# A change to a kernel

A Trainium2 kernel in raw Bass. Each change is traced through the code before it is run; then its result is given, and at the end why.

## The inputs

From the reference program:

~~~python
D_MODEL = 1024
BATCH = 1
SEQ = 256
DEPTH = 1
HEAD_DIM = 64
ROT_DIM = HEAD_DIM // 4
ROPE_THETA = 500000.0
NORM_EPS = 1e-6
NEG_INF = -1e30
BIG = 1e30
A_HEADS = 8
A_BLOCK = 256
A_TOPK = 3
A_QBLOCK = 64
B_HEADS = 8
B_KV_HEADS = 2
B_GROUP = B_HEADS // B_KV_HEADS
CMP_LEN = 32
CMP_STRIDE = 16
CMP_HIDDEN = 256
SLC_BLOCK = 64
SLC_TOPN = 16
WINDOW = 512
B_QBLOCK = 64
PEER_HEADS = 8
PEER_NKEYS = 128
PEER_N = PEER_NKEYS * PEER_NKEYS
PEER_QDIM = 256
PEER_HALF = PEER_QDIM // 2
PEER_TOPK = 16
PEER_CHUNK = 128
A_WIDTH = A_HEADS * HEAD_DIM
B_WIDTH = B_HEADS * HEAD_DIM
B_KV_WIDTH = B_KV_HEADS * HEAD_DIM
N_BRANCH = 2
IN_COLS = 3 * A_WIDTH + B_WIDTH + 6 * B_KV_WIDTH + 3 * B_HEADS + N_BRANCH * D_MODEL
DEPTH_2 = 2
N_MIXERS = 2
N_ATTN_LAYERS = (DEPTH_2 + 1) // 2
N_POOL_LAYERS = DEPTH_2 // 2
GRID_W = 64
EPS = 1e-6
N_HEADS = D_MODEL // HEAD_DIM
N_KV_HEADS = 4
GQA_GROUP = N_HEADS // N_KV_HEADS
Q_BLOCK = 128
ROPE_THETA_2 = 10000.0
ROPE_PAIRS = HEAD_DIM // 4
def setup_inputs(seed=0):
    out = dict(first_inputs(seed))
    for name, value in second_inputs(seed + 1).items():
        if name != "x":
            out[name + "_2"] = value
    return out
def setup_inputs(seed=0):
    import zlib
    import numpy as np
    out = dict(_drawn_inputs(seed))
    spreads = {}
    factors = {'b_merge': 2.994,
     'a_q_g': 4.592,
     'a_k_g': 3.921,
     'b_q_g': 3.898,
     'b_kc_g': 6.066,
     'b_ks_g': 5.519,
     'b_kw_g': 5.397,
     'cmp_pos_k': 4.72,
     'cmp_k_b1': 8.0,
     'cmp_k_b2': 8.0,
     'cmp_v_b1': 5.614,
     'cmp_v_b2': 3.386,
     'attn_norm_2': 4.946,
     'attn_q_gain_2': 8.0,
     'attn_k_gain_2': 7.574,
     'xattn_norm_2': 7.773,
     'mem_norm_2': 5.405,
     'ffn_conv_b_2': 3.004}
    for name, (base, spread) in spreads.items():
        noise = np.random.default_rng([zlib.crc32(name.encode()), seed]).standard_normal(out[name].shape)
        drawn = base * np.exp(spread * noise) if base else spread * noise
        out[name] = __import__('jax').numpy.asarray(drawn.astype(out[name].dtype))
    for name, factor in factors.items():
        out[name] = (out[name] * factor).astype(out[name].dtype)
    return out
~~~

## The kernel

This version passes the check below. Parts that the changes do not touch are left out, as marked.

~~~python
from contextlib import ExitStack
import numpy as np
import concourse.bass as bass
from concourse import mybir
F32 = mybir.dt.float32
F32R = mybir.dt.float32r
U32 = mybir.dt.uint32
BF16 = mybir.dt.bfloat16
ALU = mybir.AluOpType
ACT = mybir.ActivationFunctionType
AXX = mybir.AxisListType.X
P = 128
S = 256
T = S // P
D = 1024
KD = D // P
HD = 64
# ... lines 18 to 29 left out
PEER_HEADS, NKEYS, TOPK = 8, 128, 16
# ... lines 31 to 37 left out
GRID_W = 64
UNIT_COLS = 1024
ROT = 16
RAW = 8
NSPLIT = 4
# ... lines 43 to 64 left out
UNIT = {name: n for n, name in enumerate(UNITS)}
CHOICE = UNIT[("xk", 0, 0)]
# ... lines 67 to 69 left out
FIRST2 = UNIT[("xk", 1, 0)]
PRELOAD = 96
# ... lines 72 to 81 stand in the diff
GATES_BEHIND = {("scores", 0): (0, 3), ("scores", 1): (3, 4), ("turns", 1): (4, 5), ("scores", 3): (5, 6), ("turns", 3): (6, 7),
# ... lines 83 to 86 left out
def bank_groups():
# ... lines 88 to 100 left out
    out += [(("pq", g), "a") for g in range(3)]
# ... lines 102 to 107 stand in the diff
    for i in range(DEPTH2):
# ... lines 109 to 119 left out
GROUPS = bank_groups()
GROUP = {name: q for q, (name, _) in enumerate(GROUPS)}
RING = 4
def freed(q):
    who = GROUPS[q][1]
    return who, sum(1 for _, w in GROUPS[:q + 1] if w == who)
FILLED = {"attn": 0, "ffn0": 1, "x1": 3}
NORMS = ["norm1", "mem", "norm2", "attn", "x0", "ffn0", "pool", "x1", "ffn1", "final"]
TURNS = ["norm1", "mem0", "norm2", "mem1", "attn", "x0", "ffn0", "x1", "ffn1"]
GAINS_OF = TURNS + ["pool"]
BY_FACTORS = ("norm1", "norm2", "ffn1")
FIRST_TURN = {0: (0, 0), 1: (1, 0), 2: (2, 0), 6: (2, 1), 3: (3, 0), 7: (3, 1), 4: (6, 0), 5: (7, 0)}
FIRST_SIGNALS = {0: 1, 1: 2, 2: 3, 6: 3, 3: 4, 7: 4, 4: 5, 5: 6}
IN_HALVES = 2
SPREAD = ("norm2", "ffn1")
# ... lines 135 to 139 left out
    def __init__(self, at=0):
        self.at = at
# ... lines 142 to 145 left out
IDENT, EPSC, GAINS, IOTA = SM.take(P), SM.take(1), SM.take(len(GAINS_OF) * KD), SM.take(NKEYS)
# ... lines 147 to 154 left out
def block_stack(nc: bass.Bass, x, mem, weights, expert_u, expert_v, small, layer1, band, wide_gains, out):
    with ExitStack() as ctx:
        def sb(name, shape, dt=F32):
            return ctx.enter_context(nc.sbuf_tensor(name, shape, dt))
        def sem(name):
            return ctx.enter_context(nc.semaphore(name))
# ... lines 161 to 163 left out
        HT_room = sb("HT", [P, 2 * KD * S + 128], F32R)
        wsplit = sb("wsplit", [P, NSPLIT, 2, UNIT_COLS], F32R)
        root_table = stat[:, 10:11]
# ... lines 167 to 172 stand in the diff
            at = HT_BEGINS.get(name, 0)
            return HT_room[:, at:at + 2 * KD * S].rearrange("p (b k s) -> p b k s", b=2, k=KD)
        HT = HT_at("norm1")
        ident = smalls[:, IDENT]
        iota = smalls[:, IOTA]
# ... lines 178 to 183 left out
        def tensor(scope, name, *dims, dt=F32):
            return scope.enter_context(nc.sbuf_tensor(name, [P, *dims], dt))
        def area(t, cols, *dims, dt=None):
            v = t[:, cols.take(int(np.prod(dims)))]
            if dt is not None:
                v = v.bitcast(dt)
            names = " ".join(f"d{i}" for i in range(len(dims)))
            sizes = {f"d{i}": d for i, d in enumerate(dims)}
            return v.rearrange(f"p ({names}) -> p {names}", **sizes) if len(dims) > 1 else v
        def f32(ap):
            return ap.bitcast(F32)
# ... lines 195 to 217 left out
        c.at = 20 * S
        rtmp1 = area(attn1, c, 2, T, 8, ROT)
        c.at = 20 * S
# ... lines 221 to 225 left out
        c.at = 20 * S + 2048
# ... lines 227 to 259 left out
        pick = tensor(choice, "pick", 16 * S + T * PEER_HEADS * 2 * NKEYS + 6500)
# ... lines 261 to 263 left out
        srep = area(pick, c, 2, NKEYS)
# ... lines 265 to 268 left out
        tv = area(pick, c, T, PEER_HEADS, TOPK)
        ti = area(pick, c, T, PEER_HEADS, TOPK, dt=U32)
        tab = area(pick, c, 2, T * PEER_HEADS * TOPK, dt=U32)
        ptab = area(pick, c, 4 * T * PEER_HEADS * TOPK // 2, dt=BF16).rearrange("p (a t k h) -> p a t k h", a=4, t=T, k=TOPK)
        at16 = area(pick, c, T * PEER_HEADS * TOPK, dt=BF16).rearrange("p (s n) -> p s n", s=2)
# ... lines 274 to 295 stand in the diff
        H2 = tensor(second, "H2", T, D)
        inner = ExitStack()
# ... lines 298 to 333 left out
            return head_block(n, NORMED, projq, sq1, hstat1)
# ... lines 335 to 342 stand in the diff
                return raw0[:, slot, :] if slot < 4 else raw1a[:, slot - 4, :]
            return raw1b[:, slot, :] if slot < 4 else raw0[:, slot - 4, :]
# ... lines 345 to 347 left out
        w_landed = [sem(f"w_landed{s}") for s in range(RAW)]
        w_hi, w_freed = sem("w_hi_made"), sem("w_freed")
        w_lo_up0 = sem("w_lo_of_first_up_by_pool")
        w_lo_key1 = sem("w_lo_of_second_key_by_pool")
        w_lo_out, w_lo_cmp = sem("w_lo_out_by_vector"), sem("w_lo_odd_of_compression_by_vector")
# ... lines 353 to 365 stand in the diff
        bank_full = sem("bank_full")
        bank_freed = {"a": sem("bank_freed_by_scalar"), "d": sem("bank_freed_by_vector")}
        norm_half = sem("norm_half")
        warm_made, first_turned = sem("warm_tile_made"), sem("first_turned")
        half_hi, half_lo = sem("first_half_of_unit_hi"), sem("first_half_of_unit_lo")
        norm_sq, norm_root, norm_h, norm_t = sem("norm_sq"), sem("norm_root"), sem("norm_h"), sem("norm_t")
        norm_a, norm_d = sem("norm_hi_by_scalar"), sem("norm_lo_by_vector")
# ... lines 373 to 381 left out
        last_gate_full, cmp_value = sem("last_gate_full"), sem("cmp_value")
# ... lines 383 to 388 stand in the diff
        a_w, a_v = sem("a_weighted"), sem("a_times_v")
# ... lines 390 to 395 left out
        def bank(name):
            return PS[4 + GROUP[name] % RING]
        def wait_full(eng, name):
            eng.wait_ge(bank_full, sum(1 for n, _ in GROUPS[:GROUP[name] + 1] if n[0] not in ("ya", "yb", "y2", "pt2", "yx", "xvb", "held", "mt") and n != ("mg", 7)))
        def wait_freed(eng, name):
            who, count = freed(GROUP[name])
            if who == "x":
                eng.wait_ge(xvb_out[name[1]], 1)
            elif who == "n":
                eng.wait_ge(norm_d, KD * TURNS.index("mem0") + 2 * (name[1] + 1))
            elif who == "m":
                eng.wait_ge(last_gate_made, 4)
            elif who == "t":
                eng.wait_ge(t_out, JOBS["self"] + 2 * (name[1] + 1))
            else:
                eng.wait_ge(bank_freed[who], count)
# ... lines 412 to 415 left out
        def lo_made(u):
# ... lines 417 to 433 left out
            return w_lo_even, u // 2 + 1 - (1 if u > UP0 else 0) - (0 if u < CHOICE else (FIRST2 - CHOICE) // 2)
        def wait_expert_slot(eng, u):
            if u - FIRST2 < 3:
# ... lines 437 to 449 stand in the diff
                "win": lambda: ("win", at[0], 3), "qkv": lambda: ("qkv", at[0], 3), "xv1": lambda: ("xv1", at[0], 3), "mg": lambda: ("mg", 2 * at[0] + 1),
# ... lines 451 to 456 left out
        def units_of_turn(name):
            first = {"norm1": ("win", 0, 0), "norm2": ("wq", 0), "attn": ("qkv", 0, 0), "x": ("xq",), "ffn": ("ffu",)}
            key = first.get(name) or first.get(name[:-1])
# ... lines 460 to 462 left out
        def turned_chunk(name, c):
            b, half = (c % 4, c // 4) if name in SPREAD else (c // 2, c % 2)
# ... lines 465 to 467 left out
        def first_chunk(c):
            b, half = FIRST_TURN[c]
# ... lines 470 to 473 left out
        def tok(t):
            return slice(t * P, (t + 1) * P)
# ... lines 476 to 552 left out
        def _(sp):
            def load(n, u):
                sp.dma_start(sb_raw(u), weights[n]).then_inc(w_landed[u % RAW], 16)
            def load_turns(n0, n1):
                with sp.Fori(n0 // RAW, n1 // RAW) as i:
                    for s in range(RAW):
                        made, count = lo_made(n0 + s - RAW)
                        sp.wait_ge(made, i * (RAW // 2) + (count - n0 // 2))
                        load(i * RAW + s, n0 + s)
            def load_units(u0, u1):
# ... lines 563 to 576 stand in the diff
                load(u, u)
            sp.dma_start(smalls[:, SMALL1:], small[:, SMALL1:]).then_inc(in_more, 16)
# ... lines 579 to 639 stand in the diff
                    sp.dma_start(X2[:, n - 4, :], park[0][:, (n - 4) * D:(n - 3) * D]).then_inc(in_x2, 16)
                elif n < 10:
# ... lines 642 to 648 stand in the diff
            for t in range(T):
                sp.wait_ge(v_parked[t], 16)
            load_units(n, n + RAW)
            sp.dma_start(kv_in[:, :, :], park[1:3].rearrange("w p d -> p w d")).then_inc(in_kv, 16)
# ... lines 653 to 655 left out
            sp.wait_ge(k_parked, 32)
# ... lines 657 to 667 left out
        def _(pe):
            state = {"frees": 0}
            def mm(out, lhsT, rhs, start, stop, **kw):
                ins = pe.matmul(out, lhsT, rhs, start=start, stop=stop, **kw)
                if state["frees"]:
                    ins.then_inc(w_freed, 1)
                    state["frees"] = 0
                return ins
# ... lines 676 to 690 left out
            def tiles_of(w, **sizes):
                return lambda part: w(part).rearrange("p (k n) -> p k n", **sizes)
            def open_bank(name):
                q = GROUP[name]
                if q >= RING:
                    wait_freed(pe, GROUPS[q - RING][0])
                return PS[4 + q % RING]
# ... lines 698 to 1133 left out
            for m in range(8):
# ... lines 1135 to 1144 left out
                elif hp < 3:
# ... lines 1146 to 1148 left out
                    ins.then_inc(bank_full, 1)
                if t == 1:
                    feature_groups(("pq",), ("wq",), queries_behind(hp), HT)
            feature_tile(open_bank(("xk", 0, 0))[:, S:2 * S], ("xk", 0, 1), memT).then_inc(bank_full, 1)
            feature_groups(("xk", 0), ("xk", 0), range(1, 4), memT)
            wide("xv0", ("xv", 0), memT, KD, lambda k: None)
            turn_by_banks(memN, lambda n: pe.wait_ge(wide_out, 4 * WIDE.index("xv0") + n + 1))
# ... lines 1156 to 1179 stand in the diff
                        ins = mm3(PS[4 + 2 * t + h][:, :], lambda a: wexp[:, s % 2, a, tok(t)],
                                  lambda b: wsplit[:, s, b, h * 512:(h + 1) * 512], start, stop, skip_group_check=True)
                        if stop:
                            ins.then_inc(wide_done, 1)
# ... lines 1184 to 1202 stand in the diff
                    open_bank(("xk", 1, g))
                b = bank(("xk", 1, g))
# ... lines 1205 to 1208 left out
                if c == 1:
                    ins.then_inc(bank_full, 1)
            pe.wait_ge(wide_out, 4 * WIDE.index("peer") + GROUP["xk", 1, 0] % RING + 1)
# ... lines 1212 to 1284 left out
        def _(pool):
            def lo_turn(i, n0, slots):
                for s in slots:
                    pool.wait_ge(w_hi, i * RAW + (s + 1))
# ... lines 1289 to 1295 stand in the diff
                for w in range(2):
# ... lines 1297 to 1303 left out
            for u in range(UP0, UP2):
                pool.wait_ge(w_hi, u + 1)
                pool.tensor_tensor(wsplit[:, u % NSPLIT, 1, :], sb_raw(u), f32(wsplit[:, u % NSPLIT, 0, :]),
# ... lines 1307 to 1330 stand in the diff
                               f32(wsplit[:, (FIRST2 + 1) % NSPLIT, 0, :]), ALU.subtract).then_inc(lo_made(FIRST2 + 1)[0], 1)
        @block.scalar
        def _(act):
            split, limit, halves = [0], [FIRST2], [0]
            def split_to(u1):
                for u in range(split[0], min(u1, limit[0])):
                    act.wait_ge(w_landed[u % RAW], 16 * (u // RAW + 1))
# ... lines 1338 to 1405 left out
            def copy_bank(name, dst, width=512, rows=P, scale=1.0):
                full(name)
                src = bank(name)[0:rows, 0:width]
                if len(dst.shape) == 3:
                    src = src.rearrange("p (a b) -> p a b", a=dst.shape[1])
                act.activation(dst, src, ACT.Copy, scale=scale).then_inc(bank_freed["a"], 1)
# ... lines 1412 to 1576 left out
            act.activation(kout[:, 1, :], bank(("xk", 0, 0))[:, S:2 * S], ACT.Copy).then_inc(bank_freed["a"], 1)
            for g in range(1, 4):
                copy_bank(("xk", 0, g), kout[:, 2 * g:2 * g + 2, :])
# ... lines 1580 to 1641 stand in the diff
            split_to(FIRST2 + 4)
# ... lines 1643 to 1645 left out
            act.dma_start(park[3][:, 0:512], kout2[:, 0:2, :].rearrange("p k s -> p (k s)")).then_inc(k_parked, 16)
# ... lines 1647 to 1724 left out
        def _(dve):
# ... lines 1726 to 1736 left out
            def link(ins):
                ins.then_inc(chain, 1)
                links[0] += 1
                dve.wait_ge(chain, links[0])
# ... lines 1741 to 1792 left out
            def copy_bank(name, dst, src):
                full(name)
                dve.tensor_copy(dst, src).then_inc(bank_freed["d"], 1)
# ... lines 1796 to 2110 left out
            def by_rank(ap):
                return ap.rearrange("p t h k -> p t k h")
# ... lines 2113 to 2134 left out
            def pick():
# ... lines 2136 to 2146 left out
                for s in range(2):
                    half = slice(s * T * P, (s + 1) * T * P)
# ... lines 2149 to 2151 left out
            def top16(values, spare, v, ix):
                link(dve.max(v[:, 0:8], values))
                dve.max_index(ix[:, 0:8], v[:, 0:8], values)
                link(dve.match_replace(spare, v[:, 0:8], values, LOW))
# ... lines 2156 to 2164 stand in the diff
                for h in range(2 * (m // 2), 2 * (m // 2) + 2):
# ... lines 2166 to 2179 left out
            dve.tensor_tensor(tv[:, :, :, :], tv[:, :, :, :], gsum[:, 0, :, :].unsqueeze(3).to_broadcast([P, T, 8, TOPK]),
                              ALU.subtract).then_inc(gate_less, 1)
            norm_out("mem1", memT)
            pick_positions()
            pick()
# ... lines 2185 to 2243 stand in the diff
            for t in range(T):
                for h in range(2):
                    wait_wide_done(dve, "peer", t, h)
                    o = X2[:, t, h * 512:(h + 1) * 512]
                    dve.tensor_tensor(o, o, PS[4 + 2 * t + h][:, :], ALU.add).then_inc(wide_out, 1)
# ... lines 2249 to 2287 left out
                            dve.tensor_tensor(o, o, bank(("py", t, g2))[:, :], ALU.add).then_inc(pool_done, 1)
# ... lines 2289 to 2350 left out
    at = np.cumsum([0, 512, 512, 512, 512, 128, 128, 128, 128, 128, 128, 24])
# ... lines 2352 to 2393 left out
    row, col = np.floor(pos / GRID_W).astype(np.float32), (pos % GRID_W).astype(np.float32)
    ang = np.stack([row[:, None] * inv, col[:, None] * inv], axis=1)
    rope2 = np.stack([np.cos(ang), np.sin(ang)]).reshape(2, T, P, 2, 16).transpose(2, 0, 1, 3, 4)
    tokens = np.arange(S)
# ... lines 2398 to 2451 left out
        args.append(nc.dram_tensor(name, v.shape, F32, kind="ExternalInput").ap())
# ... lines 2453 to 2456 left out
~~~

## The check

Each version is built for the chip and then run in the instruction-level simulator with its race detector on. The run must end, and the outputs must be finite and agree with the reference within bounds. A version can fail by a data race, a semaphore race, a deadlock, NaN or inf, wrong values, a read of memory that it has not written, or a refusal by the build. The simulator fills memory that was never written with NaN and refuses most reads of bytes that still belong to an earlier tile.

## Change 1, to the kernel above

~~~diff
--- before.py
+++ after.py
@@ -72,10 +72,10 @@
 ALONE, ALONE_END = FIRST2, len(UNITS)
 EARLY = 12
 BULK = NKEYS - EARLY
-SHIFT = 16
-ZEROED = 16
-ZERO_BEHIND = {53: 11, 64: 1, 68: 1, 72: 1, 76: 1, 80: 1}
-ROWS = NKEYS * NKEYS * S
+KEPT = 4
+TOGETHER = 4
+HOT_GROUPS = S // TOGETHER
+FIRST_HOT, HOT_SPAN = 2, 112
 QK_ORDER = (0, 4, 1, 5, 2, 3, 6)
 CMP_ROWS = B_HEADS * N_CMP
 TURNED_SLOTS = {"ab": 4, "self": 2}
@@ -102,6 +102,7 @@
     for hp in range(4):
         out += [(("sc", m), "a") for m in (2 * hp, 2 * hp + 1)] + [(("pq", g), "a") for g in queries_behind(hp)]
     out += [(("xk", 0, g), "a") for g in range(4)] + [(("ua", e), "a") for e in range(EARLY)]
+    out += [(("et", m), "aad"[m]) for m in range(3)]
     out += [(("xk", 1, 0), "a")]
     out += [(("qkv", n, t), "da"[t]) for n in range(3) for t in range(T)]
     out += [(("xv1", 0, t), "a") for t in range(T)]
@@ -167,6 +168,9 @@
         ropeg = sb("ropeg", [P, 2, 4, T, 2, 16])
         act_e = sb("act_e", [P, 2, S])
         wexp = sb("wexp", [P, 2, 2, S], F32R)
+        under_raw0 = ExitStack()
+        hot_a = under_raw0.enter_context(nc.sbuf_tensor("hot_a", [P, 2, TOGETHER, NKEYS], F32R))
+        under_raw0.close()
         raw0 = sb("raw0", [P, 4, UNIT_COLS])
         PS = [ctx.enter_context(nc.psum_tensor(f"bank{b}", [P, 512], F32)) for b in range(8)]
         def HT_at(name):
@@ -274,22 +278,38 @@
         i16b = area(pick, c, TOPK * T * PEER_HEADS, dt=BF16).rearrange("p (j s t h) -> p j s t h", j=TOPK, s=2, t=T)
         onehot16 = pq[:, :, :].rearrange("p a t -> p (a t)").bitcast(BF16).rearrange("p (j n) -> p j n", j=TOPK)
         ex = area(pick, c, 2, T, TOPK * PEER_HEADS)
+        tvk = area(pick, c, T, TOPK, PEER_HEADS)
         gsum = area(pick, c, 2, T, PEER_HEADS)
-        tokens_of = area(pick, c, T)
-        assert c.at <= pick.shape[1], (c.at, pick.shape)
         memT_flat = f32(memT[:, :, :, :]).rearrange("p a k s -> p a (k s)")
         choice.close()
         first.close()
         run = ExitStack()
-        acts = tensor(run, "acts", NKEYS, S)
+        gates = tensor(run, "gates", NKEYS, S)
         run.close()
+        eT_parts = wexp[:, :, :, :].rearrange("p a b t -> p (a b) t")
+        eT = f32(eT_parts)
+        hot_b = wsplit[:, 0, :, :].rearrange("p r (t b n) -> p r t b n", t=TOGETHER, b=2)
+        iota_bank, ones_bank = PS[2][:, 0:NKEYS], PS[3][:, :].rearrange("p (t n) -> p t n", t=TOGETHER)
+        diagonal, warm_tile = act_e[:, 0, 0:P], act_e[:, 1, 0:P]
         ropeg_flat = ropeg[:, :, :, :, :, :].rearrange("p a b c d e -> p (a b c d e)")
-        row_of, gate_of = ropeg_flat[:, 0:T * P].bitcast(U32), ropeg_flat[:, T * P:2 * T * P]
-        first_gate_rows = [f32(wexp[:, 1, n, :]) for n in range(2)]
-        gate_rows = [f32(HT_room[:, n * S:(n + 1) * S]) for n in range(4)]
-        diagonal, warm_tile, zeros = act_e[:, 0, 0:P], act_e[:, 1, 0:P], act_e[:, 1, :]
-        def block_of(n):
-            return (n + SHIFT) % NKEYS
+        a_slots = [act_e[:, 0, :], act_e[:, 1, :], ropeg_flat[:, 0:S], ropeg_flat[:, S:2 * S]]
+        a_rows = [f32(HT_room[:, n * S:(n + 1) * S]) for n in range(4)]
+        def hot_block(g):
+            return FIRST_HOT + g * HOT_SPAN // HOT_GROUPS
+        def hot_groups_at(m):
+            return [g for g in range(HOT_GROUPS) if hot_block(g) == m]
+        def hot_banks(g):
+            return [PS[4 + (2 * g + n) % 4] for n in range(2)]
+        def u_slot(n):
+            return n % 3 + 1
+        def u_raw(n):
+            return sb_raw(n) if n < RAW else raw0[:, u_slot(n), :]
+        def u_landed(n):
+            return (first_landed[n], 16) if n < RAW else (landed[u_slot(n)], 16 * ((n - RAW) // 3 + 1))
+        def v_block(e):
+            return (e + NKEYS - KEPT) % NKEYS
+        def v_landed(e):
+            return landed[e % 4], 16 * (e // 4 + 1 + sum(1 for n in range(RAW, NKEYS) if u_slot(n) == e % 4))
         second = ctx.enter_context(ExitStack())
         raw1b = tensor(second, "raw1b", 4, UNIT_COLS)
         X2 = tensor(second, "X2", T, D)
@@ -335,8 +355,7 @@
         def head_block2(n):
             return head_block(n, (N_HEADS + N_KV) * HD, qkv, sq2, hstat2)
         park = nc.dram_tensor("parked", (7, P, 2048), F32).ap()
-        gate_table = nc.dram_tensor("gate_table", (ROWS, 1), F32).ap()
-        gate_blocks = gate_table.rearrange("(i p t) o -> i p (t o)", p=P, t=S)
+        a_park = nc.dram_tensor("acts_parked", (NKEYS, P, S), F32).ap()
         def sb_raw(u):
             slot = u % RAW
             if u < FIRST2:
@@ -353,13 +372,11 @@
         w_lo_alone, ropeg_made = sem("w_lo_odd_by_vector"), sem("rope_gains_made")
         w_lo_win, ropeg1_made, qcol_made = sem("w_lo_win_by_vector"), sem("rope_gains_of_layer1"), sem("query_gains_made")
         w_lo_even, w_lo_odd, w_lo_choice = sem("w_lo_by_vector"), sem("w_lo_by_pool"), sem("w_lo_even_by_pool")
-        early_landed = [sem(f"early_landed{n}") for n in range(RAW)]
+        first_landed = [sem(f"first_u_landed{n}") for n in range(RAW)]
         landed = [sem(f"expert_landed{s}") for s in range(4)]
-        g_landed = [sem(f"gates_landed{s}") for s in range(4)]
-        e_hi = sem("expert_hi_made")
-        u_lo_first, u_lo = sem("first_u_lo_by_pool"), sem("u_lo_by_vector")
-        v_lo_even, v_lo_odd = sem("v_lo_even_by_vector"), sem("v_lo_odd_by_pool")
-        zeroed, scattered = sem("table_zeroed"), sem("gates_scattered")
+        a_landed = [sem(f"acts_landed{s}") for s in range(4)]
+        e_hi, u_lo, v_lo = sem("expert_hi_made"), sem("u_lo_by_pool"), sem("v_lo_by_vector")
+        a_parked = sem("acts_parked_again")
         x_parked, k_parked, v_parked = sem("x_parked"), sem("k_parked"), [sem(f"v_parked{t}") for t in range(T)]
         m_parked, in_memT = sem("memT_parked"), sem("in_memT")
         in_k1, in_memk, pool_scaled = sem("in_k1"), sem("in_memk"), sem("pool_scaled")
@@ -383,6 +400,8 @@
         xvb_full, xvb_out = sem("memory_values_full"), [sem("memory_values_out_by_scalar"), sem("memory_values_out_by_vector")]
         t_full, t_out, y_full = sem("probsT_full"), sem("probsT_out"), sem("y_full")
         gate_less, gate_exp, ex_done = sem("gate_less"), sem("gate_exp"), sem("experts_done")
+        et_hi, iota_made, ones_made = sem("gates_hi_by_scalar"), sem("iota_in_bank"), sem("ones_made")
+        hot_made, hot_full, hot_out = sem("hot_made"), sem("hot_full"), sem("hot_out")
         a_full, a_lo = sem("a_full"), sem("a_low_half_copied")
         a_sum, a_gelu = sem("a_halves_added"), sem("a_gelu")
         a_mul, a_hi = sem("a_times_gates"), sem("a_hi_made")
@@ -437,13 +456,6 @@
                 eng.wait_ge(a_v, NKEYS - 3 + u - FIRST2)
             else:
                 wait_wide_done(eng, "peer", T - 1, 1)
-        def u_lo_made(n):
-            return (u_lo_first, n + 1) if n < EARLY else (u_lo, n - EARLY + 1)
-        def v_lo_made(e):
-            return (v_lo_odd if e % 2 else v_lo_even), e // 2 + 1
-        def wait_first_units_used(eng):
-            for u in (CHOICE - 2, FIRST2 - 2, FIRST2 - 1):
-                eng.wait_ge(*lo_made(u))
         def units_to(name):
             kind, at = name[0], name[1:]
             last = {
@@ -563,14 +575,6 @@
                 for u in range(u0, u1):
                     sp.wait_ge(*lo_made(u - RAW))
                     load(u, u)
-                    clear(ZERO_BEHIND.get(u, 0))
-            cleared = [0]
-            def clear(n):
-                rows = ROWS // ZEROED
-                for c in range(cleared[0], cleared[0] + n):
-                    part = gate_table[c * rows:(c + 1) * rows, :].rearrange("(i p t) o -> p i (t o)", p=P, t=S)
-                    sp.dma_start(part, zeros.unsqueeze(1).to_broadcast([P, NKEYS // ZEROED, S])).then_inc(zeroed, 16)
-                cleared[0] += n
             for t in range(T):
                 sp.dma_start(X1[:, t, :], x[0, tok(t), :]).then_inc(in_x[t], 16)
             for u in range(4):
@@ -579,61 +583,63 @@
             sp.dma_start(consts1, layer1).then_inc(in_layer1, 16)
             for u in range(4, RAW):
                 load(u, u)
-            sp.wait_ge(warm_made, 1)
-            load_units(RAW, FIRST2)
+            load_units(RAW, CHOICE + RAW)
+            load_turns(CHOICE + RAW, FIRST2)
             for n in range(RAW):
                 sp.wait_ge(*lo_made(FIRST2 - RAW + n))
-                sp.dma_start(sb_raw(n), expert_u[block_of(n)]).then_inc(early_landed[n], 16)
+                sp.dma_start(sb_raw(n), expert_u[n]).then_inc(first_landed[n], 16)
             for t in range(T):
                 sp.wait_ge(wide_out, 4 * WIDE.index("xv0") + 2 * (t + 1))
                 sp.dma_start(park[2][:, t * D:(t + 1) * D], Hp[:, t, :]).then_inc(v_parked[t], 16)
             sp.wait_ge(norm_d, KD * (TURNS.index("mem1") + 1))
             sp.dma_start(park[5:7].rearrange("w p d -> p w d"), memT_flat).then_inc(m_parked, 16)
-            def load_u(n, s, b):
-                sp.dma_start(raw0[:, s, :], expert_u[b]).then_inc(landed[s], 16)
-            def load_v(e, s):
-                sp.dma_start(raw0[:, s, :], expert_v[e]).then_inc(landed[s], 16)
-            def load_gates(e, s):
-                rows = first_gate_rows[e] if isinstance(e, int) and e < 2 else gate_rows[s]
-                sp.dma_start(rows, gate_blocks[e]).then_inc(g_landed[s], 16)
-            for n in range(RAW, EARLY + 4):
-                sp.wait_ge(*u_lo_made(n - 4 if n >= RAW + 4 else n - RAW))
-                load_u(n, n % 4, block_of(n))
-            with sp.Fori(EARLY // 4 + 1, (NKEYS - SHIFT) // 4) as i:
+            def park_a(n):
+                if n < EARLY:
+                    sp.wait_ge(bank_freed["a"], freed(GROUP["ua", n])[1])
+                else:
+                    sp.wait_ge(a_gelu, n - EARLY + 1)
+                sp.dma_start(a_park[n], a_slots[n % 4]).then_inc(a_parked, 16)
+            for n in range(RAW, NKEYS):
+                sp.wait_ge(u_lo, n - 2 if n >= RAW + 3 else (n // 3 * 3 + (0, 0, 1)[n % 3]) - (5 if n == RAW else 8) + 1)
+                sp.dma_start(raw0[:, u_slot(n), :], expert_u[n]).then_inc(landed[u_slot(n)], 16)
+                if n >= 6:
+                    park_a(n - 6)
+            def load_v(e, s, b):
+                sp.dma_start(raw0[:, s, :], expert_v[b]).then_inc(landed[s], 16)
+            def load_a(s, b):
+                sp.dma_start(a_rows[s], a_park[b]).then_inc(a_landed[s], 16)
+            for e in range(4):
+                if e == 0:
+                    sp.wait_ge(hot_full, HOT_GROUPS)
+                else:
+                    sp.wait_ge(u_lo, (0, NKEYS - 1, NKEYS, NKEYS - 2)[e])
+                load_v(e, e, v_block(e))
+                if e < 2:
+                    park_a(NKEYS - 6 + e)
+            sp.wait_ge(a_full, BULK)
+            sp.wait_ge(a_parked, 16 * (NKEYS - KEPT))
+            for e in range(4, 8):
+                sp.wait_ge(v_lo, e - 3)
+                load_v(e, e % 4, v_block(e))
+                load_a(e % 4, v_block(e))
+            def expert_inputs(e, s):
+                sp.wait_ge(v_lo, e - 3)
+                load_v(e, s, v_block(e))
+                sp.wait_ge(a_mul, e - 3)
+                load_a(s, v_block(e))
+            with sp.Fori(2, PRELOAD // 4) as i:
                 for s in range(4):
-                    sp.wait_ge(u_lo, i * 4 + (s - 4 - EARLY + 1))
-                    load_u(i * 4 + s, s, i * 4 + (s + SHIFT))
-            for n in range(NKEYS - SHIFT, NKEYS):
-                sp.wait_ge(*u_lo_made(n - 4))
-                load_u(n, n % 4, block_of(n))
-            for e in range(4):
-                sp.wait_ge(*u_lo_made(NKEYS - 4 + e))
-                load_v(e, e)
-                if e == 1:
-                    sp.wait_ge(scattered, 16 * T * P)
-                    load_gates(0, 0)
-                    load_gates(1, 1)
-            sp.wait_ge(a_full, BULK)
-            for e in range(2, 4):
-                load_gates(e, e)
-            def expert_inputs(e, s):
-                sp.wait_ge(*v_lo_made(e - 4))
-                load_v(e, s)
-                sp.wait_ge(a_mul, e - 3)
-                load_gates(e, s)
-            with sp.Fori(1, PRELOAD // 4) as i:
-                for s in range(4):
-                    sp.wait_ge(v_lo_odd if s % 2 else v_lo_even, i * 2 + (s // 2 - 1))
-                    load_v(i * 4 + s, s)
+                    sp.wait_ge(v_lo, i * 4 + (s - 3))
+                    load_v(i * 4 + s, s, i * 4 + (s - KEPT))
                     sp.wait_ge(a_mul, i * 4 + (s - 3))
-                    load_gates(i * 4 + s, s)
+                    load_a(s, i * 4 + (s - KEPT))
             sp.wait_ge(x_parked, 16)
             sp.wait_ge(m_parked, 16)
             for n in range((NKEYS - PRELOAD) // 2):
                 for e in range(PRELOAD + 2 * n, PRELOAD + 2 * n + 2):
                     expert_inputs(e, e % 4)
                 if n == 0:
-                    sp.wait_ge(a_mul, PRELOAD - 4)
+                    sp.wait_ge(a_mul, PRELOAD - 8)
                 if n < 4:
                     load(FIRST2 + n, FIRST2 + n)
                 elif n < 6:
@@ -642,7 +648,7 @@
                     sp.dma_start(memT2_flat[:, (n - 6) * 1024:(n - 5) * 1024],
                                  park[5 + (n - 6) // 2][:, (n - 6) % 2 * 1024:(n - 6) % 2 * 1024 + 1024]).then_inc(in_memT, 16)
             for s in range(4):
-                sp.wait_ge(*v_lo_made(NKEYS - 4 + s))
+                sp.wait_ge(v_lo, NKEYS - 3 + s)
                 load(FIRST2 + 4 + s, FIRST2 + 4 + s)
             n = FIRST2 + RAW
             sp.wait_ge(k_parked, 16)
@@ -1156,24 +1162,40 @@
             state["frees"] = True
             for n in range(EARLY):
                 b = open_bank(("ua", n))
-                pe.wait_ge(*u_lo_made(n))
-                w = tiles_of(lambda part: wsplit[:, n % 4, part, :], k=KD)
+                pe.wait_ge(u_lo, n + 1)
+                w = tiles_of(lambda part: wsplit[:, u_slot(n), part, :], k=KD)
                 for k in range(KD):
                     ins = mm3(b[:, 0:S], lambda a: w(a)[:, k, :], lambda c: HT[:, c, k, :], k == 0, k == KD - 1)
                 ins.then_inc(bank_full, 1)
-            def times_u(m, s):
-                pe.wait_ge(u_lo, m + 1)
-                if not isinstance(m, int) or m >= 2:
+            pe.wait_ge(ex_done, 1)
+            for m in range(3):
+                b = open_bank(("et", m))
+                for t in range(T):
+                    src = ex[:, m, t, :] if m < 2 else tvk[:, t, :, :].rearrange("p k h -> p (k h)")
+                    ins = pe.transpose(b[:, tok(t)], src, ident)
+                ins.then_inc(bank_full, 1)
+            def times_u(m):
+                pe.wait_ge(u_lo, m + EARLY + 1)
+                if m >= 2:
                     pe.wait_ge(a_sum, m - 1)
-                w = tiles_of(lambda part: wsplit[:, s, part, :], k=KD)
-                by_hi, by_lo = PS[s % 2][:, 0:S], PS[s % 2][:, :].rearrange("p (b n) -> p b n", b=2)
+                w = tiles_of(lambda part: wsplit[:, u_slot(m + EARLY), part, :], k=KD)
+                by_hi, by_lo = PS[m % 2][:, 0:S], PS[m % 2][:, :].rearrange("p (b n) -> p b n", b=2)
                 for k in range(KD):
                     mm(by_lo, w(0)[:, k, :], HT[:, :, k, :], k == 0, k == KD - 1, skip_group_check=True)
                 for k in range(KD):
                     ins = mm(by_hi, w(1)[:, k, :], HT[:, 0, k, :], False, k == KD - 1, skip_group_check=True)
                 ins.then_inc(a_full, 1)
-            def times_v(e, s, lo, start=False, stop=False):
-                pe.wait_ge(*lo)
+            def gate_products(g):
+                pe.wait_ge(hot_made, g + 1)
+                if g >= 2:
+                    pe.wait_ge(hot_out, 2 * (g - 1))
+                for j in range(TOGETHER):
+                    half = slice(j % 2 * 2 * NKEYS, (j % 2 + 1) * 2 * NKEYS)
+                    ins = mm(hot_banks(g)[j // 2][:, half], hot_a[:, g % 2, j, :],
+                             hot_b[:, g % 2, j, :, :].rearrange("p b n -> p (b n)"), True, True)
+                ins.then_inc(hot_full, 1)
+            def times_v(e, s, start=False, stop=False):
+                pe.wait_ge(v_lo, e + 1)
                 pe.wait_ge(a_w, e + 1)
                 for t in range(T):
                     for h in range(2):
@@ -1184,19 +1206,21 @@
                 if not stop:
                     ins.then_inc(a_v, 1)
             pe.wait_ge(norm_d, KD * (TURNS.index("mem1") + 1))
-            for m in range(4):
-                times_u(m, m)
-            with pe.Fori(1, BULK // 4) as i:
-                for s in range(4):
-                    times_u(i * 4 + s, s)
-            wait_freed(pe, ("ua", EARLY - 1))
+            for m in range(BULK):
+                for g in hot_groups_at(m):
+                    if g == 0:
+                        for n in range(3):
+                            wait_freed(pe, ("et", n))
+                    gate_products(g)
+                times_u(m)
+            pe.wait_ge(hot_out, 2 * HOT_GROUPS)
             for e in range(4):
-                times_v(e, e, v_lo_made(e), start=e == 0)
+                times_v(e, e, start=e == 0)
             with pe.Fori(1, NKEYS // 4 - 1) as i:
                 for s in range(4):
-                    times_v(i * 4 + s, s, (v_lo_odd if s % 2 else v_lo_even, i * 2 + (s // 2 + 1)))
+                    times_v(i * 4 + s, s)
             for e in range(NKEYS - 4, NKEYS):
-                times_v(e, e % 4, v_lo_made(e), stop=e == NKEYS - 1)
+                times_v(e, e % 4, stop=e == NKEYS - 1)
             pe.wait_ge(in_memT, 64)
             def mem_key(g, c):
                 if c == 0:
@@ -1289,7 +1313,7 @@
                     pool.tensor_tensor(wsplit[:, s % NSPLIT, 1, :], sb_raw(n0 + s), f32(wsplit[:, s % NSPLIT, 0, :]),
                                        ALU.subtract).then_inc(lo_made(n0 + s)[0], 1)
             odd = range(1, RAW, 2)
-            pool.memset(zeros, 0.0).then_inc(warm_made, 1)
+            pool.memset(warm_tile, 0.0).then_inc(warm_made, 1)
             pool.wait_ge(in_more, 16)
             for n in range(5):
                 gain = smalls[:, HG1][:, n * ROT:(n + 1) * ROT].rearrange("p (x j) -> p x j", x=2)
@@ -1307,24 +1331,9 @@
                                    ALU.subtract).then_inc(lo_made(u)[0], 1)
             with pool.Fori(CHOICE // RAW, FIRST2 // RAW) as i:
                 lo_turn(i, CHOICE, range(RAW))
-            for n in range(EARLY):
+            for n in range(NKEYS):
                 pool.wait_ge(e_hi, n + 1)
-                src = sb_raw(n) if n < RAW else raw0[:, n % 4, :]
-                pool.tensor_tensor(wsplit[:, n % 4, 1, :], src, f32(wsplit[:, n % 4, 0, :]), ALU.subtract).then_inc(u_lo_first, 1)
-            pool.wait_ge(zeroed, 16 * ZEROED)
-            pool.wait_ge(ex_done, 1)
-            for h in range(PEER_HEADS):
-                if h:
-                    pool.wait_ge(scattered, 16 * T * TOPK * h)
-                for t in range(T):
-                    for k in range(TOPK):
-                        n = t * P + k * PEER_HEADS + h
-                        pool.indirect_dma_start(gate_table, bass.IndirectOffsetOnAxis(row_of[:, n:n + 1], 0), gate_of[:, n:n + 1],
-                                                None, compute_op=ALU.add).then_inc(scattered, 16)
-            with pool.Fori(0, NKEYS // 4) as i:
-                for s in (1, 3):
-                    pool.wait_ge(e_hi, i * 4 + (NKEYS + s + 1))
-                    pool.tensor_tensor(wsplit[:, s, 1, :], raw0[:, s, :], f32(wsplit[:, s, 0, :]), ALU.subtract).then_inc(v_lo_odd, 1)
+                pool.tensor_tensor(wsplit[:, u_slot(n), 1, :], u_raw(n), f32(wsplit[:, u_slot(n), 0, :]), ALU.subtract).then_inc(u_lo, 1)
             pool.wait_ge(w_hi, FIRST2 + 2)
             pool.wait_ge(*lo_made(FIRST2))
             pool.tensor_tensor(wsplit[:, (FIRST2 + 1) % NSPLIT, 1, :], sb_raw(FIRST2 + 1),
@@ -1580,62 +1589,70 @@
             wait_freed(act, ("xk", 0, 3))
             act.dma_start(park[1], kout[:, :, :].rearrange("p k s -> p (k s)")).then_inc(k_parked, 16)
             split_to(FIRST2)
-            def first_part(s, turn, src=None):
+            def first_part(s, turn, src):
                 act.wait_ge(*turn)
-                act.activation(wsplit[:, s, 0, :], raw0[:, s, :] if src is None else src, ACT.Copy).then_inc(e_hi, 1)
+                act.activation(wsplit[:, s, 0, :], src, ACT.Copy).then_inc(e_hi, 1)
             def first_part_of_u(n):
-                if n < 4:
-                    act.wait_ge(w_freed, FIRST2 - NSPLIT + n + 1)
+                if n < 3:
+                    act.wait_ge(w_freed, FIRST2 - 2 + n)
+                elif n < EARLY + 3:
+                    wait_full(act, ("ua", n - 3))
                 else:
-                    wait_full(act, ("ua", n - 4))
-                if n < RAW:
-                    first_part(n % 4, (early_landed[n], 16), sb_raw(n))
+                    act.wait_ge(a_full, n - 3 - EARLY + 1)
+                first_part(u_slot(n), u_landed(n), u_raw(n))
+            def first_part_of_v(e):
+                if e == 0:
+                    act.wait_ge(hot_full, HOT_GROUPS)
+                elif e < 4:
+                    act.wait_ge(a_full, (0, BULK - 1, BULK, BULK - 2)[e])
                 else:
-                    first_part(n % 4, (landed[n % 4], 16 * (n // 4 - 1)))
-            for n in range(3):
+                    act.wait_ge(a_v, e - 3)
+                first_part(e % 4, v_landed(e), raw0[:, e % 4, :])
+            for n in range(2):
                 first_part_of_u(n)
             for t in range(T):
                 for h in range(2):
                     wait_wide_done(act, "xv0", t, h)
                     act.activation(Hp[:, t, h * 512:(h + 1) * 512], PS[2 * t + h][:, :], ACT.Copy).then_inc(wide_out, 1)
             norm_out("mem1", memT)
-            act.wait_ge(x_parked, 16)
+            first_part_of_u(2)
+            def wait_a_slot(n):
+                if n >= 4:
+                    act.wait_ge(a_parked, 16 * (n - 3))
             for n in range(EARLY):
-                if n == RAW:
-                    for t in range(T):
-                        act.wait_ge(v_parked[t], 16)
+                wait_full(act, ("ua", n))
+                wait_a_slot(n)
+                act.activation(a_slots[n % 4], bank(("ua", n))[:, 0:S], ACT.Gelu_apprx_tanh).then_inc(bank_freed["a"], 1)
                 first_part_of_u(n + 3)
-                wait_full(act, ("ua", n))
-                act.activation(acts[:, block_of(n), :], bank(("ua", n))[:, 0:S], ACT.Gelu_apprx_tanh).then_inc(bank_freed["a"], 1)
+                if n == 0:
+                    act.activation(iota_bank, iota, ACT.Copy).then_inc(iota_made, 1)
                 if n == 5:
                     act.wait_ge(gate_less, 1)
                     act.activation(tv[:, :, :, :], tv[:, :, :, :], ACT.Exp).then_inc(gate_exp, 1)
-            act.wait_ge(k_parked, 16)
-            act.wait_ge(m_parked, 16)
-            act.wait_ge(zeroed, 16 * ZEROED)
-            act.wait_ge(ex_done, 1)
-            def u_step(i, s, shift):
-                act.wait_ge(a_full, i * 4 + (s + 1))
-                act.activation(act_e[:, s % 2, :], PS[s % 2][:, S:2 * S], ACT.Copy).then_inc(a_lo, 1)
-                first_part((s + 3) % 4, (landed[(s + 3) % 4], i * 16 + 16 * ((EARLY + s + 3) // 4 - 1)))
-                act.wait_ge(a_sum, i * 4 + (s + 1))
-                act.activation(acts[:, bass.ds(i * 4 + (EARLY + s + shift), 1), :], act_e[:, s % 2, :].unsqueeze(1),
-                               ACT.Gelu_apprx_tanh).then_inc(a_gelu, 1)
-            wraps = (NKEYS - SHIFT - EARLY) // 4
-            with act.Fori(0, wraps) as i:
-                for s in range(4):
-                    u_step(i, s, SHIFT)
-            with act.Fori(wraps, BULK // 4) as i:
-                for s in range(4):
-                    u_step(i, s, SHIFT - NKEYS)
-            for j in range(3, 8):
-                if j >= 4:
-                    act.wait_ge(a_v, j - 3)
-                first_part(j % 4, (landed[j % 4], 16 * ((NKEYS + j) // 4 - 1)))
+            for m in range(2):
+                copy_bank(("et", m), eT_parts[:, m, :], S)
+            wait_full(act, ("et", 2))
+            act.activation(eT_parts[:, 2, :], bank(("et", 2))[:, 0:S], ACT.Copy).then_inc(et_hi, 1)
+            for m in range(BULK):
+                n = EARLY + m
+                a = a_slots[n % 4]
+                wait_a_slot(n)
+                act.wait_ge(a_full, m + 1)
+                act.activation(a, PS[m % 2][:, S:2 * S], ACT.Copy).then_inc(a_lo, 1)
+                if n + 3 < NKEYS:
+                    first_part_of_u(n + 3)
+                else:
+                    first_part_of_v(n + 3 - NKEYS)
+                act.wait_ge(a_sum, m + 1)
+                act.activation(a, a, ACT.Gelu_apprx_tanh).then_inc(a_gelu, 1)
+            for e in range(3, 8):
+                first_part_of_v(e)
+            before = v_landed(8)[1] - 2 * 16
+            assert all(v_landed(e)[1] == 16 * (e // 4) + (before if e % 4 == 0 else v_landed(e % 4)[1]) for e in range(8, NKEYS))
             with act.Fori(2, NKEYS // 4) as i:
                 for s in range(4):
                     act.wait_ge(a_v, i * 4 + (s - 3))
-                    first_part(s, (landed[s], i * 16 + 16 * (NKEYS // 4 - 1)))
+                    first_part(s, (landed[s], i * 16 + v_landed(s)[1]), raw0[:, s, :])
             limit[0] = len(UNITS)
             split_to(FIRST2 + 3)
             norm_sums_by_halves("attn", X2, H2, after_wide("peer"))
@@ -2156,9 +2173,6 @@
                 link(dve.max(v[:, 8:16], spare))
                 return dve.max_index(ix[:, 8:16], v[:, 8:16], spare)
             split_to(CHOICE)
-            link(dve.tensor_tensor(srep[:, 0, :], ident, iota, ALU.mult))
-            link(dve.tensor_reduce(tokens_of[:, 0:1], srep[:, 0, :], AXX, ALU.add))
-            link(dve.tensor_scalar(tokens_of[:, 1:2], tokens_of[:, 0:1], float(P), None, ALU.add))
             for m in range(8):
                 wait_freed(dve, ("sc", m))
                 t = m % 2
@@ -2185,59 +2199,84 @@
             dve.wait_ge(gate_exp, 1)
             link(dve.tensor_reduce(gsum[:, 0, :, :], tv[:, :, :, :], AXX, ALU.add))
             link(dve.reciprocal(gsum[:, 1, :, :], gsum[:, 0, :, :]))
-            link(dve.tensor_tensor(gate_of.rearrange("p (t k h) -> p t k h", t=T, k=TOPK), by_rank(tv[:, :, :, :]),
-                                   gsum[:, 1, :, :].unsqueeze(2).to_broadcast([P, T, TOPK, PEER_HEADS]), ALU.mult))
-            expert, key2 = (ex[:, m].rearrange("p t n -> p (t n)") for m in (1, 0))
-            link(dve.scalar_tensor_tensor(out=expert, in0=expert, scalar=float(NKEYS), in1=key2, op0=ALU.mult, op1=ALU.add))
+            dve.tensor_tensor(tvk[:, :, :, :], by_rank(tv[:, :, :, :]),
+                              gsum[:, 1, :, :].unsqueeze(2).to_broadcast([P, T, TOPK, PEER_HEADS]), ALU.mult).then_inc(ex_done, 1)
+            dve.wait_ge(et_hi, 1)
+            dve.tensor_tensor(eT_parts[:, 3, :], bank(("et", 2))[:, 0:S], eT[:, 2, :], ALU.subtract).then_inc(bank_freed["d"], 1)
+            for m in range(3):
+                wait_freed(dve, ("et", m))
+            dve.wait_ge(iota_made, 1)
+            dve.wait_ge(u_lo, RAW)
+            dve.wait_ge(x_parked, 16)
+            dve.wait_ge(k_parked, 16)
+            dve.wait_ge(m_parked, 16)
             for t in range(T):
-                ins = dve.tensor_scalar(row_of[:, tok(t)], ex[:, 1, t, :], float(S), tokens_of[:, t:t + 1], ALU.mult, ALU.add)
-            ins.then_inc(ex_done, 1)
-            def second_part(s, turn, made):
-                dve.wait_ge(e_hi, turn)
-                dve.tensor_tensor(wsplit[:, s, 1, :], raw0[:, s, :], f32(wsplit[:, s, 0, :]), ALU.subtract).then_inc(made, 1)
-            def add_halves(m, s):
+                dve.wait_ge(v_parked[t], 16)
+            def second_part(s, e):
+                dve.wait_ge(e_hi, e + (NKEYS + 1))
+                dve.tensor_tensor(wsplit[:, s, 1, :], raw0[:, s, :], f32(wsplit[:, s, 0, :]), ALU.subtract).then_inc(v_lo, 1)
+            def add_halves(m):
+                a = a_slots[(EARLY + m) % 4]
                 dve.wait_ge(a_lo, m + 1)
-                dve.tensor_tensor(act_e[:, s % 2, :], PS[s % 2][:, 0:S], act_e[:, s % 2, :], ALU.add).then_inc(a_sum, 1)
-            def weigh(e, s, turn):
-                dve.wait_ge(g_landed[s], turn)
-                if isinstance(e, int) and e < 2:
-                    dve.wait_ge(a_gelu, BULK - 1 + e)
-                a = acts[:, bass.ds(e, 1), :] if not isinstance(e, int) else acts[:, e:e + 1, :]
-                g = first_gate_rows[e] if isinstance(e, int) and e < 2 else gate_rows[s]
-                w = act_e[:, s % 2, :]
-                dve.tensor_tensor(w.unsqueeze(1), a, g.unsqueeze(1), ALU.mult).then_inc(a_mul, 1)
+                dve.tensor_tensor(a, PS[m % 2][:, 0:S], a, ALU.add).then_inc(a_sum, 1)
+            def make_hots(g):
+                tokens = slice(TOGETHER * g, TOGETHER * (g + 1))
+                all_keys = iota_bank.unsqueeze(1).to_broadcast([P, TOGETHER, NKEYS])
+                key = lambda row: eT[:, row, tokens].unsqueeze(2).to_broadcast([P, TOGETHER, NKEYS])
+                dve.tensor_tensor(ones_bank, all_keys, key(1), ALU.is_equal).then_inc(ones_made, 1)
+                if g >= 2:
+                    dve.wait_ge(hot_full, g - 1)
+                dve.tensor_tensor(hot_a[:, g % 2, :, :], all_keys, key(0), ALU.is_equal)
+                dve.wait_ge(ones_made, g + 1)
+                dve.tensor_tensor(hot_b[:, g % 2, :, :, :], ones_bank.unsqueeze(2).to_broadcast([P, TOGETHER, 2, NKEYS]),
+                                  eT[:, 2:4, tokens].rearrange("p b t -> p t b").unsqueeze(3).to_broadcast([P, TOGETHER, 2, NKEYS]),
+                                  ALU.mult).then_inc(hot_made, 1)
+            def gates_out(g):
+                dve.wait_ge(hot_full, g + 1)
+                for n, b in enumerate(hot_banks(g)):
+                    at = TOGETHER * g + 2 * n
+                    dve.tensor_reduce(gates[:, :, at:at + 2].rearrange("p i t -> p t i"),
+                                      b[:, :].rearrange("p (t b n) -> p t n b", t=2, b=2), AXX, ALU.add).then_inc(hot_out, 1)
+            def weigh(e, s, b, turn=0):
+                if isinstance(e, int) and e < KEPT:
+                    a = w = a_slots[e]
+                    dve.wait_ge(a_gelu, BULK - KEPT + e + 1)
+                else:
+                    a, w = a_rows[s], act_e[:, s % 2, :]
+                    dve.wait_ge(a_landed[s], turn)
+                g = gates[:, bass.ds(b, 1), :] if not isinstance(b, int) else gates[:, b:b + 1, :]
+                dve.tensor_tensor(w.unsqueeze(1), a.unsqueeze(1), g, ALU.mult).then_inc(a_mul, 1)
                 if not isinstance(e, int) or e >= 2:
                     dve.wait_ge(a_v, e - 1)
                 dve.wait_ge(a_mul, e + 1)
                 dve.tensor_copy(wexp[:, s % 2, 0, :], w).then_inc(a_hi, 1)
                 dve.wait_ge(a_hi, e + 1)
                 dve.tensor_tensor(wexp[:, s % 2, 1, :], w, f32(wexp[:, s % 2, 0, :]), ALU.subtract).then_inc(a_w, 1)
-            for n in range(EARLY, EARLY + 3):
-                second_part(n % 4, n + 1, u_lo)
-            with dve.Fori(0, BULK // 4 - 1) as i:
-                for s in range(4):
-                    add_halves(i * 4 + s, s)
-                    second_part((s + 3) % 4, i * 4 + (EARLY + s + 4), u_lo)
-            for m in range(BULK - 4, BULK):
-                if m == BULK - 1:
-                    weigh(0, 0, 16)
-                add_halves(m, m % 4)
-                if m == BULK - 4:
-                    second_part(3, NKEYS, u_lo)
-                elif m != BULK - 2:
-                    e = m - (BULK - 3)
-                    second_part(e, NKEYS + e + 1, v_lo_even)
-            for e in range(1, 8):
-                weigh(e, e % 4, 16 * (e // 4 + 1))
-                if e % 2:
-                    second_part((e + 3) % 4, NKEYS + e + 4, v_lo_even)
+            for m in range(BULK):
+                for g in hot_groups_at(m):
+                    gates_out(g)
+                add_halves(m)
+                for g in hot_groups_at(m + FIRST_HOT):
+                    make_hots(g)
+                if m == BULK - 3:
+                    dve.wait_ge(hot_out, 2 * HOT_GROUPS)
+                    second_part(0, 0)
+                    weigh(0, 0, v_block(0))
+                if m == BULK - 2:
+                    weigh(1, 1, v_block(1))
+                    second_part(1, 1)
+            second_part(2, 2)
+            for e in range(2, 8):
+                weigh(e, e % 4, v_block(e), 16 * (e // 4))
+                second_part((e + 1) % 4, e + 1)
             with dve.Fori(2, NKEYS // 4 - 1) as i:
                 for s in range(4):
-                    weigh(i * 4 + s, s, i * 16 + 16)
-                    if s % 2:
-                        second_part((s + 3) % 4, i * 4 + (NKEYS + s + 4), v_lo_even)
+                    weigh(i * 4 + s, s, i * 4 + (s - KEPT), i * 16)
+                    second_part((s + 1) % 4, i * 4 + (s + 1))
             for e in range(NKEYS - 4, NKEYS):
-                weigh(e, e % 4, 16 * (e // 4 + 1))
+                weigh(e, e % 4, v_block(e), 16 * (e // 4))
+                if e + 1 < NKEYS:
+                    second_part((e + 1) % 4, e + 1)
             split[0], limit[0] = FIRST2, len(UNITS)
             split_to(FIRST2 + 1)
             dve.wait_ge(in_x2, 32)
~~~

### Trace

**Step 1. Hunks in order.**
- Constants: SHIFT, ZEROED, ZERO_BEHIND and ROWS go. KEPT=4, TOGETHER=4, HOT_GROUPS=64, FIRST_HOT=2 and HOT_SPAN=112 come.
- `bank_groups`: three "et" groups follow "ua".
- `hot_a` is laid under raw0. `acts` becomes `gates`. `eT` aliases wexp, `hot_b` is wsplit slot 0, iota and ones sit in PS[2] and PS[3]. There are four `a_slots` (act_e, ropeg), four `a_rows` (HT_room), and `u_slot`, `u_raw`, `u_landed`, `v_block`, `v_landed`.
- DRAM: `a_park` replaces the gate table.
- Semaphores: `first_landed`, `a_landed`, one `u_lo` by Pool, one `v_lo` by Vector, `a_parked`, `et_hi`, `iota_made`, `ones_made`, `hot_made/full/out`.
- SP: clears go; U loads use three slots of raw0, acts are parked, and V and a rows are loaded.
- PE: `et` transposes, `gate_products`, and unrolled `times_u`.
- Pool: the low part of every U; scatters go.
- ACT: gelu into `a_slots`, `et` copies, and first parts of U and V.
- DVE: low part of eT, one-hots, gate reduces, `weigh`.

**Step 2. hot_a and hot_b.** `hot_a` is 2·4·128·4 = 4096 bytes, exactly raw0 slot 0. Does a U load touch slot 0 later? `return n % 3 + 1` gives 1..3, so only first unit 0 lies there. DVE's `dve.wait_ge(u_lo, RAW)` comes after Pool's read of it, and Pool's read follows ACT's. `hot_b` is wsplit slot 0, last read by PE before the "et" transposes, and DVE waits on `et_hi`, which comes after them. V block 0 enters slot 0 only after `hot_full` reaches 64. This place closes.

**Step 3. gates over the old tensors.** The 128 KiB tensor replaces `acts` at the same size. Its first write is `gates_out(0)`, behind `x_parked`, `k_parked`, `m_parked`, `v_parked[t]`, the "et" frees and `u_lo` 8 (units 4..7 in raw1a). Those are the waits printed for it, and they cover the printed readers.

**Step 4. wsplit slots of the first units.** Units 0, 1, 2 take slots 1, 2, 3, last holding FIRST2-3..FIRST2-1. `act.wait_ge(w_freed, FIRST2 - 2 + n)` asks for FIRST2-2, FIRST2-1 and FIRST2, which match. Unit 3 goes to slot 1 behind `wait_full(("ua", 0))`. Fine.

**Step 5. Raw slots of the first units against the new loads.** `u_raw(n)` is `sb_raw(n) if n < RAW`, so unit 1 lies in raw0[1], unit 2 in raw0[2] and unit 3 in raw0[3]. Loads from n=8 go to `raw0[:, u_slot(n), :]`:
- n=8: slot 3, over unit 3, needing `u_lo` ≥ 4. The expression gives 6+1-5+1 = 3.
- n=9: slot 1, over unit 1, needing 2. It gives 9+0-8+1 = 2.
- n=10: slot 2, over unit 2, needing 3. It gives 9+0-8+1 = 2.
- n=11: slot 3, over unit 8, needing 9. It gives 9.

Two thresholds are one short. Does another wait cover them?

For n=10, SP has passed `park_a(2)`, which waits for ACT to free ("ua", 2). PE filled that bank after `u_lo` 3, so unit 2 is consumed. That one is covered.

For n=8 the load precedes `park_a(2)`. SP's earlier waits are the units before FIRST2, `wide_out` for xv0, and `norm_d` through mem1. ACT reads raw0[3] in `first_part_of_u(3)`, issued after the gelu of ("ua", 0) and after `wait_full(("ua", 0))`. Pool reads it after `e_hi` 4. `u_lo` ≥ 3 says only that Pool finished unit 2, whose first part ACT makes before the gelu loop. Nothing makes SP wait for ACT's or Pool's read of raw0[3].

Thus the DMA of U block 8 writes raw0[3] unordered with two reads of U block 3. While it flies, ACT still has a 256-column gelu before a 1024-column copy out of that slot, so the accesses can also meet in time.

**Step 6. Parking.** `for n in range(RAW, NKEYS)` calls `park_a(n - 6)` for 2..121, and the V loop adds 122 and 123. That makes 122 transfers. Who parks 0 and 1? `if n >= 6` is always true from n=8, and no other printed call exists.

The waiters: `wait_a_slot(126)` asks for 16·123 = 1968, while the total possible is 16·122 = 1952. SP's `a_parked, 16 * (NKEYS - KEPT)` asks for 1984. Both are out of reach. ACT passes n=125 (needs 122) and stops at n=126. This is a hang near the end of the U phase. `a_park[0]` would also never be written, though `v_block(4)` is 0.

**Step 7. a_parked as one semaphore.** ACT at n waits for 16·(n-3) while later parks can be in flight. The DMA page of the Trainium skill warns that two DMAs in flight sharing one semaphore let the later one's early engine completions fill the count. With the parks starting at 2, the wait at n=7 (count 64: parks 2..5) can have park 6 outstanding. This is a further weakness, first met after the n=8 load.

**Step 8. Hot groups.** hot_block(0)=2, and hot_block(63)=2+110=112. DVE makes group g at m = hot_block-2, before PE needs it at m = hot_block. Group 63 is made at m=110. Buffers g%2 are guarded by `hot_full ≥ g-1`. Banks alternate 4,5 and 6,7, and PE waits `hot_out ≥ 2(g-1)`. `ones_bank` is rewritten by DVE only after its `hot_b` read, which `hot_made` follows; the next group's `hot_b` use waits on `ones_made`. DVE reads `all_keys` from PSUM with `eT` from SBUF, and `ones_bank` with `eT`: one PSUM tensor each, which is legal. No fault is met there before step 5's.

**Step 9. V slots.** e=1 waits `u_lo` 127 (unit 126, slot 1), e=2 waits 128 (unit 127, slot 2), e=3 waits 126 (unit 125, slot 3). All three are right. Whether old readers of act_e or ropeg, `diagonal` among them, have finished rests on lines left out.

**Step 10. Weighing.** Two faults stand on printed lines. The load of U block 8 into raw0[3] is unordered with ACT's and Pool's reads of U block 3 on every schedule, and it comes at the start of the expert phase. The shortage of two parks hangs ACT at n=126, over a hundred blocks later. With the race detector on, the race should be reported first, with the hang as the alternative.

Verdict before the run: it fails with a data race (chance of passing: 3 in 100).

### Result

The version failed with a data race.

~~~text
PsumBankConflict: PSUM bank conflict (core 0): Activation WRITE(bank2) and the earlier DVE READ(bank2) both use PSUM bank 2, partitions 0-31, and nothing orders them: the earlier instruction is DVE instruction #619 and engine Activation is only synchronized with DVE instructions through #363.
Prior Instruction I-15562 : DVE TensorScalarPtr wait:S[norm_hi_by_scalar]>=30 out=[dt.float32r@memT_set+3328:[[4096, 128], [1, 256]]] in=[dt.float32@bank2_set+256:[[512, 128], [1, 256]], dt.float32@smalls_set+158:[[1334, 128], [1, 1]], dt.float32@memT_set+1280:[[4096, 128], [1, 256]]] op0=AluOpType.mult reverse0=False op1=AluOpType.subtract reverse1=False apply_transpose=False is_tensor_scalar_addr=False is_scalar_tensor_tensor=True is_tensor_tensor_scan=False negate_second_output=False  update:S[norm_lo_by_vector]++1
Current Instruction I-12220 : ACT Activation out=[dt.float32@bank2_set:[[512, 128], [1, 128]]] in=[dt.float32@smalls_set+209:[[1334, 128], [1, 128]], 0, 1, 0] func=ActivationFunctionType.Copy  update:S[iota_in_bank]++1
~~~

## Trying a fix

ACT instruction I-12220, `act.activation(iota_bank, iota, ACT.Copy)` at `n == 0`, writes bank 2 while DVE instruction I-15562, #619, may still read it. That DVE read makes the low part of `norm_out("mem1", memT)`, waiting for `norm_hi_by_scalar` 30. ACT is synchronized only through #363: finishing its own half proves nothing about DVE's. The added iota copy set this off. A repair can count all `norm_d` increments through mem1, 8·4 = 32, before the copy; doing so at `EARLY - 1` keeps ACT's `gate_exp` ahead of the wait. The trace's other faults need mending too: U block 8 needs `u_lo` 4 and block 10 needs 3, parks 0 and 1 are missing, and one `a_parked` semaphore serves several parks in flight. One per slot separates them.

~~~diff
--- before.py
+++ after.py
@@ -377,5 +377,5 @@
         a_landed = [sem(f"acts_landed{s}") for s in range(4)]
         e_hi, u_lo, v_lo = sem("expert_hi_made"), sem("u_lo_by_pool"), sem("v_lo_by_vector")
-        a_parked = sem("acts_parked_again")
+        a_parked = [sem(f"acts_parked_again{s}") for s in range(4)]
         x_parked, k_parked, v_parked = sem("x_parked"), sem("k_parked"), [sem(f"v_parked{t}") for t in range(T)]
         m_parked, in_memT = sem("memT_parked"), sem("in_memT")
@@ -599,10 +599,10 @@
                 else:
                     sp.wait_ge(a_gelu, n - EARLY + 1)
-                sp.dma_start(a_park[n], a_slots[n % 4]).then_inc(a_parked, 16)
+                sp.dma_start(a_park[n], a_slots[n % 4]).then_inc(a_parked[n % 4], 16)
             for n in range(RAW, NKEYS):
-                sp.wait_ge(u_lo, n - 2 if n >= RAW + 3 else (n // 3 * 3 + (0, 0, 1)[n % 3]) - (5 if n == RAW else 8) + 1)
+                sp.wait_ge(u_lo, n - 2 if n >= RAW + 3 else u_slot(n) + 1)
                 sp.dma_start(raw0[:, u_slot(n), :], expert_u[n]).then_inc(landed[u_slot(n)], 16)
-                if n >= 6:
-                    park_a(n - 6)
+                for b in range(0 if n == RAW else n - 6, n - 5):
+                    park_a(b)
             def load_v(e, s, b):
                 sp.dma_start(raw0[:, s, :], expert_v[b]).then_inc(landed[s], 16)
@@ -618,5 +618,6 @@
                     park_a(NKEYS - 6 + e)
             sp.wait_ge(a_full, BULK)
-            sp.wait_ge(a_parked, 16 * (NKEYS - KEPT))
+            for s in range(4):
+                sp.wait_ge(a_parked[s], 16 * ((NKEYS - KEPT) // 4))
             for e in range(4, 8):
                 sp.wait_ge(v_lo, e - 3)
@@ -1619,5 +1620,5 @@
             def wait_a_slot(n):
                 if n >= 4:
-                    act.wait_ge(a_parked, 16 * (n - 3))
+                    act.wait_ge(a_parked[n % 4], 16 * (n // 4))
             for n in range(EARLY):
                 wait_full(act, ("ua", n))
@@ -1625,5 +1626,6 @@
                 act.activation(a_slots[n % 4], bank(("ua", n))[:, 0:S], ACT.Gelu_apprx_tanh).then_inc(bank_freed["a"], 1)
                 first_part_of_u(n + 3)
-                if n == 0:
+                if n == EARLY - 1:
+                    act.wait_ge(norm_d, KD * (TURNS.index("mem1") + 1))
                     act.activation(iota_bank, iota, ACT.Copy).then_inc(iota_made, 1)
                 if n == 5:
~~~

`norm_d` 32 puts DVE's last mem1 read before the bank 2 write, and DVE asks for `iota_made` only after the "et" copies, so no cycle appears. Each park slot gets 31 transfers, matching the last waits of 496, and a slot's next park follows ACT's wait for the previous one. Three semaphores are added. The remaining risk is an old reader of `ropeg` or `warm_tile` on left-out lines, which the first fault may have hidden; success is somewhat more likely than not. Chance of passing: 66 in 100.

The patched version failed with a data race.

~~~text
RaceCondition: Single-core race (core 0)
WRITE(bank3) without proper synchronization with prior op READ(bank3) which is DVE instruction #669, but this WRITE is only synchronized with DVE instructions through #667.
Prior Instruction I-15654 : DVE TensorTensor wait:S[ones_made]>=1 out=[dt.float32r@wsplit_set:[[8192, 128], [1, 1024]]] in=[dt.float32@bank3_set:[[512, 128], [128, 4], [0, 2], [1, 128]], dt.float32@wexp_set+512:[[1024, 128], [1, 4], [256, 2], [0, 128]]] op=AluOpType.mult  update:S[hot_made]++1
Current Instruction I-15657 : DVE TensorTensor out=[dt.float32@bank3_set:[[512, 128], [1, 512]]] in=[dt.float32@bank2_set:[[512, 128], [0, 4], [1, 128]], dt.float32@wexp_set+260:[[1024, 128], [1, 4], [0, 128]]] op=AluOpType.is_equal  update:S[ones_made]++1
~~~

### A second try, on top of the first

The first fault is gone: ACT's iota copy passed, and another race that it hid now shows. DVE instruction I-15654, #669, forms `hot_b` by reading the ones in bank 3. DVE instruction I-15657 is the next group's `is_equal`, which overwrites that bank while synchronized only through #667. `ones_made` counts the write before #669, and for the early groups nothing waits for the read; being on one engine does not close this. Step 8's argument holds for the read after the write, not for the write after the read. The added `make_hots` set it off. A repair can wait until `hot_made` shows g finished groups before writing the ones of group g. The other DVE rewrites printed for this phase already stand behind later DVE counts or answers from PE or ACT.

~~~diff
--- before.py
+++ after.py
@@ -2226,4 +2226,6 @@
                 all_keys = iota_bank.unsqueeze(1).to_broadcast([P, TOGETHER, NKEYS])
                 key = lambda row: eT[:, row, tokens].unsqueeze(2).to_broadcast([P, TOGETHER, NKEYS])
+                if g:
+                    dve.wait_ge(hot_made, g)
                 dve.tensor_tensor(ones_bank, all_keys, key(1), ALU.is_equal).then_inc(ones_made, 1)
                 if g >= 2:
~~~

Each `hot_b` instruction adds one to `hot_made`, so count g means that groups 0 to g-1 have read bank 3. The count depends only on earlier DVE instructions, so the wait adds no cycle and no semaphore race. What remains untested is the later part: strided writes into `gates`, the hand-over to the V blocks at n = 125 to 127, and the following layer with its shifted bank ring. The printed counts agree there, which makes a pass likely. Chance of passing: 77 in 100.

The patched version passed the check.

The check passed, so both reported races are gone. It was not run on a chip, and no hunk was tested alone. The iota copy gives up its early place; there, landed U block 8 already implies `norm_d` 32, so that wait adds no order. Try 2's "for the early groups" is false: groups 1, 5, ..., 61 lacked the order. Try 1 counts block 10 among the faults, but `park_a(2)` covered it.

## Why change 1 failed

The first rule, from the PSUM page of the Trainium skill: two engines must be ordered per bank and quadrant, even at disjoint columns. Here the write covers columns 0 to 127 and the read 256 to 511. Before the change no printed line had ACT write bank 2, and PE starts its `times_u` products behind its own wait on `norm_d` for mem1.

The second rule, borne out by the second message: the simulator does not take program order on DVE as order between a read and a later overwrite of the same bytes. `gates_out` supplies that order where groups stand two blocks apart, because its wait on `hot_full` implies `hot_made`. Their distances repeat as 1, 2, 2, 2 blocks. At a distance of 1 the next ones are written before that wait, which happens for g = 1, 5, ..., 61. No run shows that a chip would meet this second pair: the stale case that the VectorE page of the Trainium skill measures is a read after a write, and here the write follows the read. The last patch may therefore only answer the check.

On a chip (not run), an overlap in time of the two engines on bank 2 would raise PSUM_COLLISION, with wrong data for the reader likely.

The trace in hindsight. Right outcome, wrong cause: step 10 rested on step 5's load race. The pair on bank 2 was never tested. Step 8 examined the iota bank's operands, not its earlier readers, so its "No fault is met there before step 5's" is false.

Step 10, "the race should be reported first": the bank 2 conflict was. SP's load of block 8 follows its own `norm_d` wait for mem1. Step 5's claim that ACT "still has a 256-column gelu" was a schedule guess.

Step 8, "`ones_bank` is rewritten by DVE only after its `hot_b` read": no wait ordered it for every group, as the first try's run showed; the patched version adds `dve.wait_ge(hot_made, g)`.

Recounted and standing, though no run settles any of them alone: threshold 3 where 4 is needed, 122 parks (1952) against 1968 and 1984, and the shared `a_parked`. The patched version has none: `u_slot(n) + 1` gives 4, blocks 0 to 2 are parked after the load of block 8, and each slot has a semaphore.

To carry over. When a change places a constant in a PSUM bank, find the bank's last reader on every engine, at any column, and the writer's wait that covers it. The writer's own finished share of a job split between engines does not show that the other engine is done. When a bank is rewritten in rounds, look also, for this check, for the wait that covers the last read on the writer's own engine, in every round.
